# A change to a kernel

A Trainium2 kernel in raw Bass. Each change is traced through the code before it is run; then its result is given, and at the end why.

## The inputs

From the reference program:

~~~python
D_MODEL = 1024
BATCH = 1
SEQ = 256
DEPTH = 1
DEC_BATCH = 1
DEC_SEQ = 64
PAST_LEN = 256
CHUNK = 64
EPS = 1e-6
MLSTM_HEADS = 4
MLSTM_HEAD_DIM = D_MODEL // MLSTM_HEADS
MLSTM_WIDTH = MLSTM_HEADS * MLSTM_HEAD_DIM
CONV_W = 4
GMLP_GROUPS = 4
GMLP_WIDTH = D_MODEL
GMLP_GROUP_DIM = GMLP_WIDTH // GMLP_GROUPS
GMLP_CHUNK = 128
N_MEM = 256
MEM_HEADS = 4
MEM_HEAD_DIM = D_MODEL // MEM_HEADS
MEM_WIDTH = MEM_HEADS * MEM_HEAD_DIM
N_BRANCH = 3
N_GROUPS = 4
EXPERTS_PER_GROUP = 8
N_EXPERTS = N_GROUPS * EXPERTS_PER_GROUP
TOP_K = 2
D_EXPERT = 256
IN_COLS = 4 * MLSTM_WIDTH + 2 * MLSTM_HEADS + 2 * GMLP_WIDTH + MEM_WIDTH + N_BRANCH * D_MODEL
kernel_name = "hybrid_mlstm_gmlp_memattn_hmoe_step"
~~~

The reference program's inputs, by name, type and shape:

~~~text
x_prompt: float32 [1, 256, 1024]
x_sample: float32 [1, 64, 1024]
mem_prompt: float32 [1, 256, 1024]
cache_mem_k: float32 [1, 1, 256, 4, 256]
cache_mem_v: float32 [1, 1, 256, 4, 256]
state_mlstm_C: float32 [1, 1, 4, 256, 256]
state_mlstm_n: float32 [1, 1, 4, 256]
state_mlstm_m: float32 [1, 1, 4]
state_mlstm_conv: float32 [1, 1, 3, 2048]
norm_mix_g: float32 [1, 1024]
w_in: float32 [1, 1024, 10248]
mlstm_i_b: float32 [1, 4]
mlstm_f_b: float32 [1, 4]
mlstm_conv_w: float32 [1, 4, 2048]
mlstm_conv_b: float32 [1, 2048]
mlstm_norm_g: float32 [1, 1024]
gmlp_norm_g: float32 [1, 1024]
gmlp_norm_b: float32 [1, 1024]
gmlp_w_s: float32 [1, 4, 128, 128]
gmlp_b_s: float32 [1, 4, 128]
mem_norm_g: float32 [1, 1024]
w_mem_k: float32 [1, 1024, 1024]
w_mem_v: float32 [1, 1024, 1024]
w_br_mlstm: float32 [1, 1024, 1024]
w_br_gmlp: float32 [1, 1024, 1024]
w_br_mem: float32 [1, 1024, 1024]
w_out: float32 [1, 1024, 1024]
norm_moe_g: float32 [1, 1024]
w_router_group: float32 [1, 1024, 4]
b_router_group: float32 [1, 4]
w_router_expert: float32 [1, 1024, 32]
b_router_expert: float32 [1, 32]
w_exp_gate: float32 [1, 32, 1024, 256]
w_exp_up: float32 [1, 32, 1024, 256]
w_exp_down: float32 [1, 32, 256, 1024]
norm_final_g: float32 [1024]
~~~

## The kernel

This version passes the check below. Parts that the changes do not touch are left out, as marked.

~~~python
import numpy as np
from contextlib import ExitStack
import concourse.bass as bass
from concourse import mybir
FP32 = mybir.dt.float32
FP32R = mybir.dt.float32r
I32 = mybir.dt.int32
U32 = mybir.dt.uint32
ALU = mybir.AluOpType
ACT = mybir.ActivationFunctionType
AX = mybir.AxisListType
D = 1024
KC = D // 128
TP, TS = 256, 64
T = TP + TS
TILES = [(0, 128), (128, 128), (256, 64)]
H, HD = 4, 256
CW = 4
NMEM = 256
G, EPG, DE = 4, 8, 256
E = G * EPG
GW = EPG + 2
EPS = 1e-6
QSCALE = HD ** -0.5
RING = 2
UW = 2048
RAWW = (CW - 1) + TP + (CW - 1) + TS
SRAW = CW - 1 + TP
CONVW = RAWW - (CW - 1)
WTW = TP + 128 + TS
SLOTS = 128
LEVELS = -(-T // SLOTS)
NS = 7
STREAM = []
# ... lines 35 to 39 left out
NU = len(STREAM)
AT = {what: u for u, what in enumerate(STREAM)}
ROWS_AT = {5: 1, 9: 2, 17: 3}
NO_ROW = 512
QK0, V0, O0, I0, F0, U0, GV0, MQ0, GATE0 = 0, 2048, 3072, 4096, 4100, 4104, 5128, 6152, 7176
RES_ORDER = ((0, 1, 2), (0, 1, 2), (0, 1, 2), (2, 0, 1))
P_MIX, P_MEM, P_MOE, P_HN, P_CW, P_CB, P_ALL = 0, 8, 16, 24, 32, 96, 112
def make_steps():
    units, steps = [], []
    def step(kind, *args, ring="ms", eng="D", **kw):
        steps.append(dict(kind=kind, args=args, ring=ring, eng=eng, **kw))
    def unit(*what):
        units.append(what)
        return len(units) - 1
# ... lines 54 to 113 left out
    def event():
        if events:
            f, h = events.pop(0)
            f(h)
# ... lines 118 to 122 left out
    def branch_out(b, w, ev=lambda: None):
        for u in range(4):
            ng = unit("w_in", GATE0 + b * D + u * 256)
            nb = unit(w, u * 256)
            for c in (2 * u, 2 * u + 1):
                step("gate", b, c, ring="pj", eng="A", unit=ng, last=c % 2 == 1)
            for c in (2 * u, 2 * u + 1):
                step("br", b, c, ring="pj", eng="D", unit=nb, last=c % 2 == 1)
                ev()
# ... lines 132 to 168 left out
STEPS, UNITS = make_steps()
NBANK = {"pj": 4, "ms": 4, "hx": 3}
_seen = {("pj", "A"): 0, ("pj", "D"): 0, ("ms", "A"): 0, ("ms", "D"): 0, ("hx", "A"): 0, ("hx", "D"): 0}
_ring_steps = {"pj": [], "ms": [], "hx": []}
_by_name = {}
# ... lines 174 to 181 left out
def build_kernel(nc, ins, outs):
    I, O = ins, outs
    ctx = ExitStack()
    with ctx:
        def sb(name, shape, dt=FP32):
            return ctx.enter_context(nc.sbuf_tensor(name, shape, dt))
        def sem(name):
            return ctx.enter_context(nc.semaphore(name))
        place = [0]
        ARENA = 48544
        ARENA_AT = 229344 - 4 * ARENA
        arena = nc.alloc_sbuf_tensor_at("arena", [128, ARENA], FP32, offset=ARENA_AT, align_bytes=32)
        def rounded(name, off, *dims):
            return nc.alloc_sbuf_tensor_at(name, [128, *dims], FP32R, offset=ARENA_AT + 4 * off, align_bytes=32)
        def at(off, *dims):
            n = int(np.prod(dims))
            assert off + n <= ARENA, (off, n)
            v = arena[:, off:off + n]
            if len(dims) == 2:
                v = v.rearrange("p (a b) -> p a b", b=dims[1])
            elif len(dims) == 3:
                v = v.rearrange("p (a b c) -> p a b c", b=dims[1], c=dims[2])
            elif len(dims) == 4:
                v = v.rearrange("p (a b c d) -> p a b c d", b=dims[1], c=dims[2], d=dims[3])
            return v
        def region(n):
            place[0] += n
            return place[0] - n
        x_tm = at(region(3 * D), 3, D)
        XN0 = region(2 * KC * T)
        xn_r = rounded("xn_r", XN0, 2, KC, T)
        XS = region(3 * D)
        xs_tm = at(XS, 3, D)
        h_tm = at(XS, 3, D)
        R_IG, R_F, R_AB, R_EX, R_LF, R_BC, R_A, R_M, R_MM = range(9)
# ... lines 217 to 232 left out
        mnT = at(Q0 + 2 * D + KC * T, KC, NMEM)
        u_r = rounded("u_r", Q0 + 3 * D, 2, KC, T)
        off = [Q0 + 16 * T]
        def take(*dims):
            v = at(off[0], *dims)
            off[0] += int(np.prod(dims))
            return v
        sT = take(2, WTW)
        c1p = take(2, HD + 2)
        c1s = take(2, HD + 2)
        assert off[0] <= Q0 + 16 * T + 4 * RAWW + 2 * CONVW
        gv_tm = at(Q0, 3, D)
        place[0] += -place[0] % 8
        B0 = place[0]
        off[0] = B0
        memk = take(2, D)
        memv = take(2, D)
# ... lines 250 to 258 left out
        wif = at(B0 + 6 * D + H * 128 + 392, KC, 128)
        off[0] = B0
        gn_g, gn_b = at(B0, D), at(B0 + D, D)
        mix_r = rounded("mix_r", B0, 2, KC, T)
        v_tm = take(3, H, HD + 2)
        oT = take(KC, T)
# ... lines 265 to 267 left out
        C0 = take(2, 2, HD + 2)
        mixT = take(KC, T)
        sg = take(2, T)
        assert off[0] <= ARENA and off[0] - B0 >= 0, off[0]
        MIX0 = B0 + 3 * H * (HD + 2) + KC * T + 3 * HD + 2 * 2 * TS + 2 * 2 * (HD + 2)
        pair_v = rounded("pair_v", MIX0, KC, 2, TS)
        pair_gv = rounded("pair_gv", Q0 + 3 * D, KC, 2, TS)
        pair_mix = rounded("pair_mix", MIX0, KC, 2, TS)
        hnT = at(B0 + 2 * KC * T, KC, T)
        SLOT_AT = (BR0, XN0, Q0, Q0 + 2 * UW, SP0 + 2 * UW, RING0, B0 + 2 * UW)
        w_r = [rounded(f"w_r{k}", o, 2, UW) for k, o in enumerate(SLOT_AT)]
        raw_w = [at(o + UW, UW) for o in SLOT_AT]
        hid = at(SP0 + 2 * D + G * 384, 2, DE)
        hidT = rounded("hidT", XN0 + 2 * UW, 2, 2, 2, 128)
        sgh = at(Q0 + 4 * UW, 2, DE)
        assert Q0 + 4 * UW + 2 * DE <= B0
        xrow = at(XS, 3, D)
        squares = x_tm
        xg = [rounded(f"xg{k}", B0 + k * 2 * KC * SLOTS, KC, 2, SLOTS) for k in range(2)]
        og = rounded("og", B0 + 2 * KC * G * SLOTS, 3, G, SLOTS)
        off[0] = B0 + 2 * KC * G * SLOTS + 3 * G * SLOTS
        pone_r = rounded("pone_r", off[0], 2, 3, G * GW)
        take(2, 3, G * GW)
        weights = take(3, G * GW)
        one = [take(3, E) for _ in range(2)]
        pone = [take(3, E) for _ in range(2)]
        key = take(3, G)
        cand = take(3, G + 1)
        first = take(3, 1)
        gmax, emax, elog = take(3, 8), take(3, 8), take(3, 8)
        ohg = take(3, G)
        masked = take(3, G, EPG)
        gid = take(3, 1)
        sel2 = take(3, 2)
        eid = take(3, 2)
        expo = take(3, G + 1)
        esum = take(3, 1)
        pw = take(3, 2)
        lg = take(3, G + E)
        assert off[0] <= ARENA, off[0]
        ident = sb("ident", [128, 128])
        iota = sb("iota", [128, E])
        slotno = sb("slotno", [128, SLOTS])
        iog = sb("iog", [128, 3, G])
        before = sb("before", [128, 128])
        onesr = sb("onesr", [4, TP])
        ones128 = sb("ones128", [128, 128])
        prT = sb("prT", [128, P_ALL])
        stT = sb("stT", [128, 56])
# ... lines 317 to 354 left out
        x_rows = nc.dram_tensor("x_rows", (T, D), FP32, kind="Internal").ap()
        pj = ctx.enter_context(nc.psum_tensor("pj", [128, 4, 512], FP32))
        ms = ctx.enter_context(nc.psum_tensor("ms", [128, 4, 512], FP32))
        BANKS = {"pj": pj, "ms": ms, "hx": ms}
# ... lines 359 to 367 left out
        ready = {"pj": sem("pj_ready"), "ms": sem("ms_ready"), "hx": sem("hx_ready")}
# ... lines 369 to 391 left out
        s_lgx, s_lge, s_route, s_pone = sem("router_arg"), sem("router_exp"), sem("routed"), sem("expert_weights_split")
        s_tokid, s_rows = sem("token_numbers"), sem("x_rows_written")
# ... lines 394 to 403 left out
        m_row, m_rowT, m_xgh, m_xgl = [sem(f"slot_rows_loaded{k}") for k in range(G)], sem("slot_rows_T"), sem("slot_x_high"), sem("slot_x_rest")
# ... lines 405 to 414 left out
        NPJ, NMS = len(_ring_steps["pj"]), len(_ring_steps["ms"])
        def done(*name):
            s = _by_name[name]
            return freed[s["ring"], s["eng"]], s["evacuated"]
        def until(engine, semaphore, value):
            if not isinstance(value, int) or value > 0:
                engine.wait_ge(semaphore, value)
        def loaded(lv, u):
            return m_full[u % NS], 32 * (u // NS + 1) + 32 * len(range(u % NS, NU, NS)) * lv
        def bank_of(s):
            return BANKS[s["ring"]][:, s["at"] % NBANK[s["ring"]], :]
        @block.sync
        def _(sp):
# ... lines 428 to 434 left out
            def load_unit(lv, u):
                x, part = STREAM[u]
                if isinstance(lv, int) and u < NS:
                    if u == 0:
                        sp.wait_ge(*done("br", 0, 7))
                    elif u == 1:
                        sp.wait_ge(*done("gate", 1, 7))
                    elif u == 2:
                        sp.wait_ge(*done("br", 1, 7))
                        sp.wait_ge(s_gvout, 16)
                    elif u == 4:
                        for j, i in enumerate(RES_ORDER[3]):
                            t0, n = TILES[i]
                            sp.wait_ge(*done("res", 3, i))
                            sp.dma_start(x_rows[t0:t0 + n, :], x_tm[0:n, i, :]).then_inc(s_rows, 16)
                        sp.wait_ge(ready["pj"], NPJ)
                    elif u == 5:
                        sp.wait_ge(u_lo, len(UNITS))
# ... lines 453 to 505 left out
        def _(pe):
            mm, tr = nc.tensor.matmul, nc.tensor.transpose
            def project(s, out_rows, out_cols, pairs):
                for k, (l, r) in enumerate(pairs):
                    last = mm(bank_of(s)[0:out_rows, 0:out_cols], l, r, start=k == 0, stop=k == len(pairs) - 1)
                return last
            def keep_busy(count):
                for _ in range(count):
                    mm(pj[:, 1, 0:128], ident[:, :], ident[:, :], start=True, stop=True)
            PARTS = ((0, 0), (0, 1), (1, 0))
            def project_samples(s, x_s, w):
                for k in range(KC):
                    for q in range(2):
                        last = mm(bank_of(s)[:, 0:256], x_s[:, k, :, :], w[:, q, k, :], start=k + q == 0, stop=k == KC - 1 and q == 1)
                return last
            def project_parts(s, out_rows, out_cols, pairs):
                return project(s, out_rows, out_cols, [pairs(k, p, q) for k in range(KC) for p, q in PARTS])
            for s in STEPS:
                kind, a = s["kind"], s["args"]
                if kind == "logits":
                    c, = a
                    if c == 0:
                        pe.wait_ge(s_par3, 16 * 4)
                    pe.wait_ge(*done("hnT", c))
                    for i, (t0, n) in enumerate(TILES):
                        last = mm(ms[0:n, 3, i * 64:i * 64 + G + E], hnT[:, c, t0:t0 + n], wr[:, c, :], start=c + i == 0, stop=c == KC - 1, skip_group_check=True)
                    if c == KC - 1:
                        last.then_inc(s_logits, 1)
                        keep_busy(4)
                if s["ring"] is None:
                    continue
                if s["at"] >= NBANK[s["ring"]]:
                    prev = _ring_steps[s["ring"]][s["at"] - NBANK[s["ring"]]]
                    pe.wait_ge(freed[s["ring"], prev["eng"]], prev["evacuated"])
                elif s["ring"] == "hx":
                    for e in "AD":
                        pe.wait_ge(freed["ms", e], _seen["ms", e])
                b = bank_of(s)
                if s["ring"] == "pj":
                    n = s["unit"]
                    if n:
                        pe.wait_ge(u_lo, n + 1)
                    w = unit_r[n % RING][:, :, :].rearrange("p a (k n) -> p a k n", n=256)
                if kind in ("mq", "qk", "o", "u", "gate", "br"):
                    c = a[-1]
                    src = xn_r
# ... lines 552 to 562 left out
                elif kind in ("memk", "memv"):
# ... lines 564 to 566 left out
                    for k in range(KC):
# ... lines 568 to 570 left out
                        for m, (p, q) in enumerate(PARTS):
                            last = mm(b[:, 0:256], mn_r[:, p, k, a[1] * 128:a[1] * 128 + 128], w[:, q, k, :], start=k + m == 0, stop=k == KC - 1 and m == 2)
                elif kind in ("v", "gv"):
                    t0, n = TILES[a[1]]
# ... lines 575 to 680 left out
                elif kind == "num":
# ... lines 682 to 686 left out
                    if i == 0:
                        last = mm(b[:, 0:w1], st[:, 0:128], v_tm[:, 0, h, 0:w1], start=True, stop=True)
                    elif i == 1:
                        mm(b[:, 0:w1], st[:, 128:256], v_tm[:, 0, h, 0:w1], start=True, stop=False)
                        last = mm(b[:, 0:w1], st[:, 256:384], v_tm[:, 1, h, 0:w1], start=False, stop=True)
                    else:
                        pe.wait_ge(s_c0[h % 2], 16 * (h // 2 + 1))
                        pe.wait_ge(s_c0n, max(h, 1))
                        mm(b[0:64, 0:w1], st[0:64, 384:448], v_tm[0:64, 2, h, 0:w1], start=True, stop=False)
                        for dk in range(2):
                            last = mm(b[0:64, 0:w1], qpT[:, h % 2, dk, :], C0[:, h % 2, dk, 0:w1], start=False, stop=dk == 1)
                elif kind == "c1":
                    h, seq, dk = a
                    pe.wait_ge(*done("kt", h, seq))
                    w1 = HD + 1
                    if seq == 0:
                        for i in range(2):
                            last = mm(b[:, 0:w1], kw[:, i, dk * 128:dk * 128 + 128], v_tm[:, i, h, 0:w1], start=i == 0, stop=i == 1)
                    else:
                        last = mm(b[:, 0:w1], kw[0:64, 2, dk * 128:dk * 128 + 128], v_tm[0:64, 2, h, 0:w1], start=True, stop=True)
                elif kind == "nT":
                    pe.wait_ge(s_ncol, 2 * H)
# ... lines 709 to 715 left out
                elif kind == "sp":
                    c, = a
                    g = c // 2
                    pe.wait_ge(s_gnd, 3)
                    pe.wait_ge(s_wsT, 1)
                    for i, (t0, n) in enumerate(TILES):
                        last = mm(b[:, t0:t0 + n], gv_tm[:, i, c * 128:c * 128 + 128], wsT[:, g, 0:n], start=True, stop=True)
                elif kind == "hnT":
                    c, = a
                    for i in RES_ORDER[c // 2]:
                        t0, n = TILES[i]
                        pe.wait_ge(*done("res", c // 2, i))
                        last = tr(b[:, t0:t0 + n], x_tm[0:n, i, c * 128:(c + 1) * 128], ident[0:n, 0:n])
                elif kind == "ranks":
                    pe.wait_ge(s_route, 1)
                    ohc = ohg.rearrange("p i g -> p (i g)")
                    mm(b[:, 0:3 * G], before[:, :], ohc, start=True, stop=False)
                    mm(b[:, G:3 * G], ones128[:, :], ohc[:, 0:2 * G], start=False, stop=False)
                    last = mm(b[:, 2 * G:3 * G], ones128[:, :], ohc[:, 0:G], start=False, stop=True)
                elif kind == "totals":
                    for i in range(3):
                        last = mm(b[:, 0:G], ones128[:, :], ohg[:, i, :], start=i == 0, stop=i == 2)
                last.then_inc(ready[s["ring"]], 1)
                if kind == "totals":
                    keep_busy(2)
            def slot_tokens(lv):
                until(pe, m_xgl, 2 * G * lv)
                if isinstance(lv, int):
                    pe.wait_ge(s_tokid, 1)
                for g in range(G):
                    pe.wait_ge(m_onehot, G * lv + g + 1)
                    b = pj[:, 0, :] if g else ms[:, 3, :]
                    for i in range(3):
                        last = mm(b[:, 2 * g:2 * g + 2], og[:, i, g, :], tokid[:, i, :], start=i == 0, stop=i == 2)
                    if g in (0, G - 1):
                        last.then_inc(m_slot, 1)
            def slot_rows_T(lv, g):
                if g == 0:
                    until(pe, m_yadd, 2 * G * lv)
                else:
                    pe.wait_ge(m_xgl, 2 * (G * lv + g))
                if g == 1:
                    for e in "AD":
                        pe.wait_ge(freed["hx", e], _seen["hx", e])
                pe.wait_ge(m_row[g], 16 * lv + 16)
                banks = pj if g == 0 else ms
                cols_of = xrow[:, g % 3, :].rearrange("s (p k) -> s k p", k=KC)
                for half in range(2):
                    for k in range(4):
                        last = tr(banks[:, 2 + half, k * 128:(k + 1) * 128], cols_of[:, 4 * half + k, :], ident[:, :])
                    last.then_inc(m_rowT, 1)
            def slot_weights(lv):
                pe.wait_ge(s_pone, 1)
                until(pe, m_htl, E * lv)
                for g in range(G):
                    for part in range(2):
                        for i in range(3):
                            cs = slice(g * GW, (g + 1) * GW)
                            last = mm(ms[:, 0, cs], og[:, i, g, :], pone_r[:, part, i, cs],
                                      start=g + part + i == 0, stop=part + i == 3, skip_group_check=True)
                last.then_inc(m_comb, 1)
            def gate_up(lv, x, part):
# ... lines 778 to 791 left out
                for j, (k, xp, wp) in enumerate(order):
                    if x % EPG == 0 and j < 8 and wp == 0:
                        pe.wait_ge(m_xgh, KC * (G * lv + g) + k0 + k + 1)
                    if x % EPG == 0 and j == 8:
                        pe.wait_ge(m_xgl, 2 * (G * lv + g) + (1 if part == "A" else 2))
                    last = mm(pj[:, x % 2, :].rearrange("p (h n) -> p h n", h=2), xg[g % 2][:, k0 + k, xp, :], w[:, wp, k, :, :],
                              start=k0 + j == 0, stop=k0 == 4 and j == 11)
                last.then_inc(m_used, 1)
            def hidden_T(lv, x):
                pe.wait_ge(m_hid, E * lv + x + 1)
                until(pe, m_htl, E * lv + x - 1)
                if x < 2:
                    pe.wait_ge(m_combined, lv + 1)
                for c in range(2):
                    last = tr(ms[:, x % 2, c * 128:c * 128 + 128], hid[:, x % 2, c * 128:c * 128 + 128], ident[:, :])
                last.then_inc(m_ht, 1)
            def down(lv, x):
# ... lines 809 to 816 left out
                for half in range(2):
                    order = [(c, xp, wp) for c in range(2) for xp, wp in PARTS]
                    if x == E - 1:
                        order = [(c, 0, wp) for c in range(2) for wp in range(2)] + [(c, 1, 0) for c in range(2)]
                    for j, (c, xp, wp) in enumerate(order):
                        if x == E - 1 and half == 0 and j == 4:
                            pe.wait_ge(m_htl, E * lv + x + 1)
                        last = mm(pj[:, 2 + half, :], hidT[:, x % 2, xp, c, :], w_r[u % NS][:, wp, c * D + half * 512:c * D + half * 512 + 512],
                                  start=e == 0 and j == 0, stop=e == EPG - 1 and j == 5)
                    if half == 0 and e == EPG - 1:
                        last.then_inc(m_yhalf, 1)
                last.then_inc(m_used, 1)
            def level(lv):
                slot_tokens(lv)
                if isinstance(lv, int):
                    keep_busy(9)
                slot_rows_T(lv, 0)
                for x in range(E):
                    g, e = x // EPG, x % EPG
                    gate_up(lv, x, "A")
                    if x == 0:
                        slot_weights(lv)
                    if x:
                        hidden_T(lv, x - 1)
                    gate_up(lv, x, "B")
                    if x:
                        down(lv, x - 1)
                    if x in ROWS_AT:
                        slot_rows_T(lv, ROWS_AT[x])
                hidden_T(lv, E - 1)
                down(lv, E - 1)
# ... lines 848 to 857 left out
        def _(act):
            af = nc.scalar.activation
            chained = [0]
            def link(ins):
                chained[0] += 1
                ins.then_inc(achain, 1)
                act.wait_ge(achain, chained[0])
# ... lines 865 to 873 left out
            def unit_first_part(n):
                act.wait_ge(unit_full[n % RING], 16 * (n // RING + 1))
                if n >= RING:
                    act.wait_ge(ready["pj"], _last_use[n - RING] + 1)
                af(unit_r[n % RING][:, 0, :], ringw[:, n % RING, :], ACT.Copy).then_inc(u_hi, 1)
            def first_unit_high(half, signal):
                cs = slice(half * (UW // 2), half * (UW // 2) + UW // 2)
                af(unit_r[0][:, 0, cs], ringw[:, 0, cs], ACT.Copy).then_inc(signal, 1)
            def memory_squares(i):
                af(xs_tm[:, i, :], mem_tm[:, i, :], ACT.Square, accum_out=ssx[:, 3 + i:4 + i]).then_inc(s_ss, 1)
            def unit_high(lv, u):
                act.wait_ge(*loaded(lv, u))
                af(w_r[u % NS][:, 0, :], raw_w[u % NS], ACT.Copy).then_inc(m_hi, 1)
            def sample_gelu(u):
                act.wait_ge(*done("gv", u, 2))
                g_ = gv_tm[0:TS, 2, u * 256:u * 256 + 256]
                af(g_, g_, ACT.Gelu_apprx_tanh).then_inc(s_gelu, 1)
            def silu(c):
                act.wait_ge(s_conv, c + 1)
                af(qkT[:, c, 0:TP], cvb[:, c % 2, 0:TP], ACT.Silu)
                af(qkT[:, c, TP:T], cvb[:, c % 2, SRAW:SRAW + TS], ACT.Silu).then_inc(s_silu, 1)
            for s in STEPS:
                kind, a = s["kind"], s["args"]
                mine = s["ring"] and s["eng"] == "A"
                if mine:
                    b, free = bank_of(s), freed[s["ring"], "A"]
                    act.wait_ge(ready[s["ring"]], s["at"] + 1)
                if kind == "memnorm":
                    for i in range(2):
# ... lines 903 to 964 left out
                elif kind == "av":
                    h, which = a
                    t0, n = (0, TP) if which == 0 else (TP, TS)
                    act.wait_ge(ready["ms"], s["at"] + 1)
                    af(br_r[:, 0, 2 * h:2 * h + 2, t0:t0 + n], bank_of(s)[:, 0:2 * n].rearrange("p (a t) -> p a t", t=n), ACT.Copy).then_inc(s_avh, 1)
                elif kind == "qk":
                    c, = a
# ... lines 972 to 990 left out
                elif kind == "v":
                    u, i = a
                    n = TILES[i][1]
                    if i == 2:
                        act.wait_ge(ready["pj"], s["at"] + 1)
                    af(v_tm[0:n, i, u, 0:HD], bank_of(s)[0:n, 0:HD], ACT.Copy).then_inc(s_top if i == 2 else free, 1)
                elif kind == "cvT":
                    af(cvs[:, a[0], :], b[0:48, 0:128], ACT.Copy).then_inc(free, 1)
# ... lines 999 to 1028 left out
                elif kind == "gv":
                    u, i = a
                    n = TILES[i][1]
                    if i == 2:
                        act.wait_ge(ready["pj"], s["at"] + 1)
                        af(gv_tm[0:n, i, u * 256:u * 256 + 256], bank_of(s)[0:n, 0:256], ACT.Copy).then_inc(s_top, 1)
                    else:
                        af(gv_tm[0:n, i, u * 256:u * 256 + 256], b[0:n, 0:256], ACT.Gelu_apprx_tanh).then_inc(free, 1)
# ... lines 1037 to 1099 left out
            def slot_x_high(lv, g):
                if g >= 2:
                    act.wait_ge(m_used, NU * lv + AT[EPG * (g - 1) - 1, "B"] + 1)
                if g == 0 and isinstance(lv, int):
                    act.wait_ge(s_gpk, 16)
                banks = pj if g == 0 else ms
                for half in range(2):
                    act.wait_ge(m_rowT, 2 * (G * lv + g) + half + 1)
                    for j in range(4):
                        k = 4 * half + j
                        af(xg[g % 2][:, k, 0, :], banks[:, 2 + half, j * SLOTS:(j + 1) * SLOTS], ACT.Copy, scale=gpk[:, k:k + 1]).then_inc(m_xgh, 1)
            def silu_gate(lv, x):
                act.wait_ge(m_used, NU * lv + AT[x, "B"] + 1)
                until(act, m_hid, E * lv + x - 1)
                if x == 0:
                    act.wait_ge(m_combined, lv + 1)
                af(sgh[:, x % 2, :], pj[:, x % 2, 0:DE], ACT.Silu, scale=comb[:, x // EPG, EPG:EPG + 1]).then_inc(m_silu, 1)
            def hidden_high(lv, x):
                act.wait_ge(m_ht, E * lv + x + 1)
                if x >= 2:
                    act.wait_ge(m_used, NU * lv + AT[x - 2, "D"] + 1)
                af(hidT[:, x % 2, 0, :, :].rearrange("p a b -> p (a b)"), ms[:, x % 2, 0:DE], ACT.Copy).then_inc(m_hth, 1)
            def group_squares(lv, g):
                if isinstance(lv, int):
                    act.wait_ge(s_rows, 48)
                for half in range(2):
                    act.wait_ge(m_yadd, 2 * (G * lv + g) + half + 1)
                    af(squares[:, g % 3, half * 512:half * 512 + 512], xrow[:, g % 3, half * 512:half * 512 + 512], ACT.Square, scale=D ** -0.5, accum_out=ssx[:, 2 * g + half:2 * g + half + 1]).then_inc(m_gss, 1)
            def group_deviation(lv, g):
                act.wait_ge(m_gvar, G * lv + g + 1)
                af(sd[:, g:g + 1], var[:, g:g + 1], ACT.Sqrt).then_inc(m_gsd, 1)
            def level(lv):
                slot_x_high(lv, 0)
                unit_high(lv, 4)
                for x in range(1, E + 1):
                    g, e = x // EPG, x % EPG
                    silu_gate(lv, x - 1)
                    if x == E:
                        if isinstance(lv, int):
                            act.wait_ge(s_sd, 5)
                        af(sd[:, 23:24], var[:, 23:24], ACT.Sqrt)
                    if x + 1 < E:
                        unit_high(lv, AT[x + 1, "A"])
                    if g and e == 2:
                        group_squares(lv, g - 1)
                    elif g and e == 4:
                        group_deviation(lv, g - 1)
                    if x - 1 in ROWS_AT:
                        slot_x_high(lv, ROWS_AT[x - 1])
                    hidden_high(lv, x - 1)
                    if x + 1 < E:
                        unit_high(lv, AT[x + 1, "B"])
                    if x < E:
                        unit_high(lv, AT[x, "D"])
                group_squares(lv, G - 1)
                group_deviation(lv, G - 1)
                act.wait_ge(m_grs, 4 * (G * lv + G))
                act.wait_ge(m_ygain, lv + 1)
                y_ = xrow[:, (G - 1) % 3, 0:512]
                af(y_, y_, ACT.Copy, scale=rs[:, G - 1:G]).then_inc(m_yfin, 1)
# ... lines 1160 to 1168 left out
        def _(dve):
            v = nc.vector
            chained = [0]
            def link(ins):
                chained[0] += 1
                ins.then_inc(dchain, 1)
                dve.wait_ge(dchain, chained[0])
            def refine(k, c0, c1, signal=None):
                dve.wait_ge(s_sd, k)
                link(v.reciprocal(rs[:, c0:c1], sd[:, c0:c1]))
                link(v.tensor_tensor(nt[:, c0:c1], rs[:, c0:c1], rs[:, c0:c1], ALU.mult))
                link(v.tensor_tensor(nt[:, c0:c1], nt[:, c0:c1], var[:, c0:c1], ALU.mult))
                link(v.tensor_scalar(nt[:, c0:c1], nt[:, c0:c1], -0.5, 1.5, ALU.mult, ALU.add))
                last = v.tensor_tensor(rs[:, c0:c1], rs[:, c0:c1], nt[:, c0:c1], ALU.mult)
                if signal is None:
                    link(last)
                else:
                    last.then_inc(signal, 1)
            def group_variance(lv, g):
                dve.wait_ge(m_gss, 2 * (G * lv + g) + 2)
                v.tensor_scalar(var[:, g:g + 1], ssx[:, 2 * g:2 * g + 1], ssx[:, 2 * g + 1:2 * g + 2], EPS, ALU.add, ALU.add).then_inc(m_gvar, 1)
                dve.wait_ge(m_gvar, G * lv + g + 1)
                v.tensor_scalar(var[:, G + g:G + g + 1], var[:, g:g + 1], -0.5, None, ALU.mult).then_inc(m_grs, 1)
            def group_scale(lv, g):
                r, q = rs[:, g:g + 1], nt[:, g:g + 1]
                n = 4 * (G * lv + g) + 1
                dve.wait_ge(m_gsd, G * lv + g + 1)
                v.reciprocal(r, sd[:, g:g + 1]).then_inc(m_grs, 1)
                dve.wait_ge(m_grs, n + 1)
                v.scalar_tensor_tensor(q, r, var[:, G + g:G + g + 1], r, ALU.mult, ALU.mult).then_inc(m_grs, 1)
                dve.wait_ge(m_grs, n + 2)
                v.scalar_tensor_tensor(r, q, 1.5, r, ALU.add, ALU.mult).then_inc(m_grs, 1)
                dve.wait_ge(m_grs, n + 3)
# ... lines 1202 to 1206 left out
            def token_onehots(g0, g1):
                for g in range(g0, g1):
                    v.tensor_tensor(og[:, :, g, :], slotno[:, :].unsqueeze(1).to_broadcast([128, 3, SLOTS]),
                                    key[:, :, g:g + 1].to_broadcast([128, 3, SLOTS]), ALU.is_equal).then_inc(m_onehot, 1)
            def slot_index(lv, k):
                dve.wait_ge(m_slot, 2 * lv + k + 1)
                if k == 0:
                    v.tensor_copy(slot_token[:, 0:1], ms[:, 3, 0:1]).then_inc(m_index, 1)
                else:
                    v.tensor_copy(slot_token[:, 1:G], pj[:, 0, 0:2 * G].rearrange("p (g a) -> p g a", a=2)[:, 1:G, 0]).then_inc(m_index, 1)
            def output_rows():
                v.tensor_scalar(slot_out[:, 0:1], ms[:, 3, 1:2], float(NO_ROW), None, ALU.add).then_inc(m_outrow, 1)
                v.tensor_scalar(slot_out[:, 1:G], pj[:, 0, 0:2 * G].rearrange("p (g a) -> p g a", a=2)[:, 1:G, 1], float(NO_ROW), None, ALU.add).then_inc(m_outrow, 1)
            def slot_x_rest(lv, g):
                if g == 0 and isinstance(lv, int):
                    dve.wait_ge(s_gpk, 16)
                banks = pj if g == 0 else ms
                for half in range(2):
                    dve.wait_ge(m_xgh, KC * (G * lv + g) + 4 * half + 4)
                    for j in range(4):
                        k = 4 * half + j
                        ins = v.scalar_tensor_tensor(xg[g % 2][:, k, 1, :], banks[:, 2 + half, j * SLOTS:(j + 1) * SLOTS], gpk[:, k:k + 1], xg[g % 2][:, k, 0, :],
                                                     ALU.mult, ALU.subtract)
                    ins.then_inc(m_xgl, 1)
            def unit_second_part(n):
                dve.wait_ge(u_hi, n + 1)
                v.tensor_tensor(unit_r[n % RING][:, 1, :], ringw[:, n % RING, :], unit_r[n % RING][:, 0, :], ALU.subtract).then_inc(u_lo, 1)
            def rest(dst, x, high, count, value, signal):
                dve.wait_ge(count, value)
                v.tensor_tensor(dst, x, high, ALU.subtract).then_inc(signal, 1)
            def unit_rest(lv, u):
                dve.wait_ge(m_hi, NU * lv + u + 1)
                v.tensor_tensor(w_r[u % NS][:, 1, :], raw_w[u % NS], w_r[u % NS][:, 0, :], ALU.subtract).then_inc(m_lo, 1)
            def conv(c):
                dve.wait_ge(*done("qk", c))
                link(v.tensor_copy(raw[:, c % 4, SRAW:SRAW + CW - 1], stT[:, 0:48].rearrange("p (j c) -> p c j", c=16)[:, c, :]))
                r, o = raw[:, c % 4, :], cvb[:, c % 2, :]
                for j in range(CW - 1):
                    ins = v.scalar_tensor_tensor(o, r[:, j:j + CONVW], prT[:, P_CW + 16 * j + c:P_CW + 16 * j + c + 1], o, ALU.mult, ALU.add)
                    if j < CW - 2:
                        link(ins)
                ins.then_inc(s_conv, 1)
            def heads_rest(i):
                t0, n = TILES[i]
                rest(br_r[:, 1, :, t0:t0 + n], oT[:, :, t0:t0 + n], br_r[:, 0, :, t0:t0 + n], s_hTh, i + 1, s_hTl)
            for s in STEPS:
                kind, a = s["kind"], s["args"]
                mine = s["ring"] and s["eng"] == "D"
                if (mine and kind != "router") or kind == "sc":
                    b, free = bank_of(s), freed[s["ring"], "D"]
                    dve.wait_ge(ready[s["ring"]], s["at"] + 1)
                if kind == "memnorm":
                    dve.wait_ge(s_ss, 2)
# ... lines 1260 to 1336 left out
                elif kind == "sc":
                    h, which = a
                    n, w = (128, 2) if which == 0 else (64, 1)
                    i0 = 0 if which == 0 else 2
                    v.tensor_reduce(nmx[0:n, h, i0:i0 + w], b[0:n, 0:w * 256].rearrange("p (a m) -> p a m", m=256), axis=AX.X, op=ALU.max, negate=True).then_inc(s_nmx, 1)
                elif kind == "probs":
                    h, which = a
# ... lines 1344 to 1451 left out
                elif kind == "sp":
# ... lines 1453 to 1460 left out
                    v.tensor_tensor(spb[:, 0:TP].rearrange("p (i t) -> p i t", t=128), b[:, 0:TP].rearrange("p (i t) -> p i t", t=128),
                                    bsb[:, g:g + 1, :].to_broadcast([128, 2, 128]), ALU.add)
                    v.tensor_tensor(spb[:, TP:T], b[:, TP:T], bsb[:, g, 0:TS], ALU.add).then_inc(free, 1)
                    dve.wait_ge(*done("sp", c))
# ... lines 1465 to 1467 left out
                elif kind == "br":
                    br, c = a
                    dve.wait_ge(*done("gate", br, c))
                    k = 8 * (2, 0, 1).index(br) + c
                    if br == 2:
# ... lines 1473 to 1492 left out
                        unit_rest(0, 1)
                elif kind == "hnT" and a[0] % 2:
                    c, = a
                    v.tensor_scalar(hnT[:, c, :], b[:, 0:T], prT[:, P_MOE + c:P_MOE + c + 1], None, ALU.mult).then_inc(free, 1)
                elif kind == "moe_var":
                    dve.wait_ge(s_ss, 5 + 12)
                    link(v.tensor_reduce(ssx[:, 20:23], sq[:, :, :], axis=AX.X, op=ALU.add))
                    v.tensor_scalar(var[:, 20:23], ssx[:, 20:23], 1.0 / D, EPS, ALU.mult, ALU.add).then_inc(s_var, 1)
                elif kind == "moe_norm":
                    refine(5, 20, 23)
                    dve.wait_ge(s_par3, 16 * 4)
                elif kind == "logits" and a[0] == 0:
                    v.memset(lg[64:128, 2, :], 0.0)
                    link(v.memset(cand, 0.5))
                    dve.wait_ge(s_const, 2)
                    v.tensor_copy(tokid[:, :, :], tokf[:, :, :]).then_inc(s_tokid, 1)
                elif kind == "lgt":
                    dve.wait_ge(s_logits, 1)
                    for i, (t0, n) in enumerate(TILES):
                        ins = v.scalar_tensor_tensor(lg[0:n, i, :], ms[0:n, 3, i * 64:i * 64 + G + E], rs[0:n, 20 + i:21 + i], wrb[0:n, :], ALU.mult, ALU.add)
                    ins.then_inc(s_lgT, 1)
                    dve.wait_ge(s_lgT, 1)
                    link(v.tensor_reduce(gmax[:, :, 0:1], lg[:, :, 0:G], axis=AX.X, op=ALU.max))
                    link(v.tensor_tensor(cand[:, :, 0:G], lg[:, :, 0:G], gmax[:, :, 0:1].to_broadcast([128, 3, G]), ALU.is_equal))
                    dve.wait_ge(s_const, 2)
                    link(v.tensor_tensor(cand[:, :, 0:G], cand[:, :, 0:G], iog[:, :, :], ALU.mult))
                    link(v.tensor_reduce(first, cand, axis=AX.X, op=ALU.max))
                    v.tensor_tensor(ohg, cand[:, :, 0:G], first.to_broadcast([128, 3, G]), ALU.is_equal).then_inc(s_route, 1)
                elif kind == "ranks":
                    ins = v.scalar_tensor_tensor(key, b[:, 0:3 * G].rearrange("p (i g) -> p i g", g=G), 1.0, ohg, ALU.add, ALU.mult)
                    ins.then_inc(free, 1)
                    dve.wait_ge(*done("ranks"))
                    token_onehots(0, 2)
                    slot_index(0, 0)
                    token_onehots(2, G)
                    v.tensor_tensor(expo[:, :, 0:G], lg[:, :, 0:G], gmax[:, :, 0:1].to_broadcast([128, 3, G]), ALU.subtract)
                    dve.wait_ge(s_route, 1)
                    for i in range(3):
                        ins = v.tensor_tensor(masked[:, i, :, :], lg[:, i, G:].rearrange("p (g e) -> p g e", e=EPG), ohg[:, i, :].unsqueeze(2).to_broadcast([128, G, EPG]), ALU.mult)
                    link(ins)
                    link(v.tensor_reduce(elog, masked.rearrange("p i g e -> p i e g"), axis=AX.X, op=ALU.add))
                    for i in range(3):
                        ins = v.max(emax[:, i, :], elog[:, i, :])
# ... lines 1536 to 1538 left out
                    output_rows()
                elif kind == "totals":
                    link(v.tensor_reduce(cnt[:, 0:1], b[0:1, 0:G], axis=AX.X, op=ALU.max))
                    v.tensor_copy(cnt[:, 3:4], cnt[:, 0:1]).then_inc(free, 1)
# ... lines 1543 to 1549 left out
                    link(ins)
                    v.tensor_scalar(gid, first, -1.0, 2.0 * G, ALU.mult, ALU.add)
                    link(v.tensor_copy(sel2, eidx[:, :, 0:2]))
                    link(v.scalar_tensor_tensor(eid, gid.to_broadcast([128, 3, 2]), float(EPG), sel2, ALU.mult, ALU.add))
                    for k in range(2):
                        ins = v.tensor_tensor(one[k], iota[:, 0:E].unsqueeze(1).to_broadcast([128, 3, E]), eid[:, :, k:k + 1].to_broadcast([128, 3, E]), ALU.is_equal)
                    link(ins)
                    dve.wait_ge(s_lge, 1)
# ... lines 1558 to 1561 left out
                    link(v.tensor_tensor(pw[:, :, 1:2], pw[:, :, 0:1], expo[:, :, G:G + 1], ALU.mult))
                    link(v.tensor_tensor(pw, pw, rs[:, 20:23].unsqueeze(2).to_broadcast([128, 3, 2]), ALU.mult))
                    for k in range(2):
                        ins = v.tensor_tensor(pone[k], one[k], pw[:, :, k:k + 1].to_broadcast([128, 3, E]), ALU.mult)
                    link(ins)
                    wide = weights.rearrange("p i (g e) -> p i g e", e=GW)
# ... lines 1568 to 1577 left out
            def hidden(lv, x):
                dve.wait_ge(m_silu, E * lv + x + 1)
                until(dve, m_ht, E * lv + x - 1)
                v.scalar_tensor_tensor(hid[:, x % 2, :], pj[:, x % 2, DE:2 * DE], comb[:, x // EPG, x % EPG:x % EPG + 1], sgh[:, x % 2, :], ALU.mult, ALU.mult).then_inc(m_hid, 1)
            def hidden_rest(lv, x):
                dve.wait_ge(m_hth, E * lv + x + 1)
                v.tensor_tensor(hidT[:, x % 2, 1, :, :].rearrange("p a b -> p (a b)"), ms[:, x % 2, 0:DE], hidT[:, x % 2, 0, :, :].rearrange("p a b -> p (a b)"),
                                ALU.subtract).then_inc(m_htl, 1)
            def y_add(lv, g, half):
                if half == 0:
                    dve.wait_ge(m_yhalf, G * lv + g + 1)
                else:
                    dve.wait_ge(m_used, NU * lv + AT[EPG * g + EPG - 1, "D"] + 1)
                x_ = xrow[:, g % 3, half * 512:half * 512 + 512]
                v.tensor_tensor(x_, x_, pj[:, 2 + half, :], ALU.add).then_inc(m_yadd, 1)
            def level(lv):
                slot_x_rest(lv, 0)
                for u in range(2, 5):
                    unit_rest(lv, u)
                dve.wait_ge(m_comb, lv + 1)
                v.tensor_copy(comb[:, :, :].rearrange("p g e -> p (g e)"), ms[:, 0, 0:G * GW]).then_inc(m_combined, 1)
                dve.wait_ge(m_combined, lv + 1)
                for x in range(1, E + 1):
                    g, e = x // EPG, x % EPG
                    hidden(lv, x - 1)
                    if g and e == 1:
                        y_add(lv, g - 1, 0)
                        y_add(lv, g - 1, 1)
                    elif g and e == 3:
                        group_variance(lv, g - 1)
                    elif g and e == 5:
                        group_scale(lv, g - 1)
                        if g == 1 and isinstance(lv, int):
                            dve.wait_ge(s_nfg, 16)
                        y_ = xrow[:, (g - 1) % 3, :]
                        v.scalar_tensor_tensor(y_, y_, rs[:, g - 1:g], nf_g[:, :], ALU.mult, ALU.mult).then_inc(m_yfin, 1)
                    if x + 1 < E:
                        unit_rest(lv, AT[x + 1, "A"])
                    if x - 1 in ROWS_AT:
                        slot_x_rest(lv, ROWS_AT[x - 1])
                    hidden_rest(lv, x - 1)
                    if x + 1 < E:
                        unit_rest(lv, AT[x + 1, "B"])
                    if x < E:
                        unit_rest(lv, AT[x, "D"])
                y_add(lv, G - 1, 0)
                y_add(lv, G - 1, 1)
                y_ = xrow[:, (G - 1) % 3, :]
                dve.wait_ge(m_gss, 2 * (G * lv + G - 1) + 1)
                v.tensor_tensor(y_[:, 0:512], y_[:, 0:512], nf_g[:, 0:512], ALU.mult).then_inc(m_ygain, 1)
                group_variance(lv, G - 1)
                group_scale(lv, G - 1)
                v.scalar_tensor_tensor(y_[:, 512:D], y_[:, 512:D], rs[:, G - 1:G], nf_g[:, 512:D], ALU.mult, ALU.mult).then_inc(m_yfin, 1)
# ... lines 1631 to 1648 left out
        def _(pool):
            g = nc.gpsimd
            pchain = ctx.enter_context(nc.semaphore("pool_chain"))
            chained = [0]
            def link(ins):
                chained[0] += 1
                ins.then_inc(pchain, 1)
                pool.wait_ge(pchain, chained[0])
# ... lines 1657 to 1669 left out
            def pair_samples(dst, x_r):
                for part in range(2):
                    g.tensor_copy(dst[:, :, part, :], x_r[:, part, :, TP:T]).then_inc(s_pair, 1)
            def load_cache_k(h):
                pool.dma_start(cmk[:, h % 2, :, :], I["cache_mem_k"][0, 0, :, h, :].rearrange("(j p) d -> p j d", p=128)).then_inc(s_cachek[h % 2], 16)
            def load_cache_v(h):
                pool.dma_start(cmv[:, h % 2, :, :], I["cache_mem_v"][0, 0, :, h, :].rearrange("(j p) d -> p j d", p=128)).then_inc(s_cachev[h % 2], 16)
            def load_state(h):
                pool.dma_start(C0[:, h % 2, :, 0:HD], I["state_mlstm_C"][0, 0, h].rearrange("(k p) e -> p k e", p=128)).then_inc(s_c0[h % 2], 16)
# ... lines 1679 to 1749 left out
                        load_state(h + 2)
                    elif seq == 1 and h == 2:
                        pool.wait_ge(*done("kt", 2, 1))
                        pool.wait_ge(*done("ss", 2))
                        pair_samples(pair_gv, xn_r)
                elif kind == "nT":
                    pool.wait_ge(*done("nT"))
                    for k, name in enumerate(("mlstm_n_prompt", "mlstm_n_sample")):
                        pool.dma_start(O[name][0, 0].rearrange("h (k p) -> (h k) p", p=128), nrow[2 * H * k:2 * H * k + 2 * H, :]).then_inc(s_nout, 16)
                elif kind == "u" and a[0] == 7:
                    pool.wait_ge(s_gnd, 3)
                    pool.dma_start(O["gmlp_v_sample"][0, 0], gv_tm[0:64, 2, :]).then_inc(s_gvout, 16)
            def gather_rows(lv, k):
                if k < 2:
                    pool.wait_ge(m_index, 2 * lv + k + 1)
                elif k == 3:
                    pool.wait_ge(m_yout[0], 16 * lv + 16)
                pool.indirect_dma_start(xrow[:, k % 3, :], None, x_rows, bass.IndirectOffsetOnAxis(slot_token[:, k:k + 1], 0)).then_inc(m_row[k], 16)
            def rows_out(lv, k):
                pool.wait_ge(m_yfin, (G + 1) * lv + k + (2 if k == G - 1 else 1))
                pool.indirect_dma_start(O["y_rows"], bass.IndirectOffsetOnAxis(slot_out[:, k:k + 1], 0), xrow[:, k % 3, :], None,
                                        bounds_check=T - 1, oob_is_err=False).then_inc(m_yout[k], 16)
            def level(lv):
                for k in range(3):
                    gather_rows(lv, k)
                pool.wait_ge(m_outrow, 2 * lv + 2)
                rows_out(lv, 0)
                gather_rows(lv, 3)
                for k in range(1, G - 1):
                    rows_out(lv, k)
            pool.wait_ge(s_rows, 48)
            pool.wait_ge(ready["pj"], NPJ)
            level(0)
            pool.wait_ge(s_more, 1)
# ... lines 1784 to 1791 left out
INS = ["x_prompt", "x_sample", "mem_prompt", "cache_mem_k", "cache_mem_v", "state_mlstm_C", "state_mlstm_n", "state_mlstm_m", "state_mlstm_conv",
# ... lines 1793 to 1795 left out
OUTS = [("y_rows", (T, D)), ("mem_k_prompt", (1, 1, NMEM, H, HD)), ("mem_v_prompt", (1, 1, NMEM, H, HD)),
# ... lines 1797 to 1799 left out
def kernel(**inputs):
    import concourse.bacc as bacc
    from concourse.bass_utils import run_bass_kernel_spmd
    nc = bacc.Bacc("TRN2", target_bir_lowering=False, num_devices=1)
    arrays, ins, outs = {}, {}, {}
    for name in INS:
        a = np.ascontiguousarray(inputs[name])
        arrays["in_" + name] = a
        ins[name] = nc.dram_tensor("in_" + name, a.shape, mybir.dt.from_np(a.dtype), kind="ExternalInput").ap()
    for name, shape in OUTS:
        outs[name] = nc.dram_tensor("out_" + name, shape, FP32, kind="ExternalOutput").ap()
# ... lines 1811 to 1815 left out
~~~

## The check

Each version is built for the chip and then run in the instruction-level simulator with its race detector on. The run must end, and the outputs must be finite and agree with the reference within bounds. A version can fail by a data race, a semaphore race, a deadlock, NaN or inf, wrong values, a read of memory that it has not written, or a refusal by the build. The simulator fills memory that was never written with NaN and refuses most reads of bytes that still belong to an earlier tile.

## Change 1, to the kernel above

~~~diff
--- before.py
+++ after.py
@@ -280,6 +280,7 @@
         hid = at(SP0 + 2 * D + G * 384, 2, DE)
         hidT = rounded("hidT", XN0 + 2 * UW, 2, 2, 2, 128)
         sgh = at(Q0 + 4 * UW, 2, DE)
+        before_r, ones_r = rounded("before_r", XN0 + 2 * UW, 128), rounded("ones_r", XN0 + 2 * UW + 128, 128)
         assert Q0 + 4 * UW + 2 * DE <= B0
         xrow = at(XS, 3, D)
         squares = x_tm
@@ -288,6 +289,8 @@
         off[0] = B0 + 2 * KC * G * SLOTS + 3 * G * SLOTS
         pone_r = rounded("pone_r", off[0], 2, 3, G * GW)
         take(2, 3, G * GW)
+        ohg_r = rounded("ohg_r", off[0], 3, G)
+        ohg = take(3, G)
         weights = take(3, G * GW)
         one = [take(3, E) for _ in range(2)]
         pone = [take(3, E) for _ in range(2)]
@@ -295,7 +298,6 @@
         cand = take(3, G + 1)
         first = take(3, 1)
         gmax, emax, elog = take(3, 8), take(3, 8), take(3, 8)
-        ohg = take(3, G)
         masked = take(3, G, EPG)
         gid = take(3, 1)
         sel2 = take(3, 2)
@@ -532,7 +534,7 @@
                     if c == KC - 1:
                         last.then_inc(s_logits, 1)
                         keep_busy(4)
-                if s["ring"] is None:
+                if s["ring"] is None or kind == "totals":
                     continue
                 if s["at"] >= NBANK[s["ring"]]:
                     prev = _ring_steps[s["ring"]][s["at"] - NBANK[s["ring"]]]
@@ -728,16 +730,17 @@
                         last = tr(b[:, t0:t0 + n], x_tm[0:n, i, c * 128:(c + 1) * 128], ident[0:n, 0:n])
                 elif kind == "ranks":
                     pe.wait_ge(s_route, 1)
-                    ohc = ohg.rearrange("p i g -> p (i g)")
-                    mm(b[:, 0:3 * G], before[:, :], ohc, start=True, stop=False)
-                    mm(b[:, G:3 * G], ones128[:, :], ohc[:, 0:2 * G], start=False, stop=False)
-                    last = mm(b[:, 2 * G:3 * G], ones128[:, :], ohc[:, 0:G], start=False, stop=True)
-                elif kind == "totals":
-                    for i in range(3):
-                        last = mm(b[:, 0:G], ones128[:, :], ohg[:, i, :], start=i == 0, stop=i == 2)
+                    pe.wait_ge(s_tokid, 1)
+                    ohc = ohg_r[:, :, :].rearrange("p i g -> p (i g)")
+                    mm(b[:, 0:3 * G], before_r[:, :], ohc, start=True, stop=False)
+                    mm(b[:, G:3 * G], ones_r[:, :], ohc[:, 0:2 * G], start=False, stop=False)
+                    last = mm(b[:, 2 * G:3 * G], ones_r[:, :], ohc[:, 0:G], start=False, stop=True)
                 last.then_inc(ready[s["ring"]], 1)
-                if kind == "totals":
-                    keep_busy(2)
+            def totals():
+                s = _by_name["totals",]
+                for i in range(3):
+                    last = mm(bank_of(s)[:, 0:G], ones_r[:, :], ohg_r[:, i, :], start=i == 0, stop=i == 2)
+                last.then_inc(ready["hx"], 1)
             def slot_tokens(lv):
                 until(pe, m_xgl, 2 * G * lv)
                 if isinstance(lv, int):
@@ -829,6 +832,7 @@
             def level(lv):
                 slot_tokens(lv)
                 if isinstance(lv, int):
+                    totals()
                     keep_busy(9)
                 slot_rows_T(lv, 0)
                 for x in range(E):
@@ -1505,6 +1509,9 @@
                     v.memset(lg[64:128, 2, :], 0.0)
                     link(v.memset(cand, 0.5))
                     dve.wait_ge(s_const, 2)
+                    dve.wait_ge(*done("gate", 1, 7))
+                    v.tensor_copy(before_r[:, :], before[:, :])
+                    v.tensor_copy(ones_r[:, :], ones128[:, :])
                     v.tensor_copy(tokid[:, :, :], tokf[:, :, :]).then_inc(s_tokid, 1)
                 elif kind == "lgt":
                     dve.wait_ge(s_logits, 1)
@@ -1517,7 +1524,7 @@
                     dve.wait_ge(s_const, 2)
                     link(v.tensor_tensor(cand[:, :, 0:G], cand[:, :, 0:G], iog[:, :, :], ALU.mult))
                     link(v.tensor_reduce(first, cand, axis=AX.X, op=ALU.max))
-                    v.tensor_tensor(ohg, cand[:, :, 0:G], first.to_broadcast([128, 3, G]), ALU.is_equal).then_inc(s_route, 1)
+                    v.tensor_tensor(ohg_r[:, :, :], cand[:, :, 0:G], first.to_broadcast([128, 3, G]), ALU.is_equal).then_inc(s_route, 1)
                 elif kind == "ranks":
                     ins = v.scalar_tensor_tensor(key, b[:, 0:3 * G].rearrange("p (i g) -> p i g", g=G), 1.0, ohg, ALU.add, ALU.mult)
                     ins.then_inc(free, 1)
@@ -1762,6 +1769,8 @@
             def gather_rows(lv, k):
                 if k < 2:
                     pool.wait_ge(m_index, 2 * lv + k + 1)
+                if k == 1:
+                    pool.wait_ge(m_row[0], 16 * lv + 16)
                 elif k == 3:
                     pool.wait_ge(m_yout[0], 16 * lv + 16)
                 pool.indirect_dma_start(xrow[:, k % 3, :], None, x_rows, bass.IndirectOffsetOnAxis(slot_token[:, k:k + 1], 0)).then_inc(m_row[k], 16)
~~~

### Trace

1. Hunks in order.
 - `before_r, ones_r`: FP32R views of 128 words each at XN0 + 2*UW and XN0 + 2*UW + 128.
 - `ohg_r` and `ohg` share 12 words straight after `pone_r`. The old `ohg` take goes, so `weights` to `elog` move up 12 words.
 - The PE step loop skips "totals", along with its ring wait.
 - "ranks" uses the FP32R operands and adds a wait on `s_tokid`. The old totals branch and `keep_busy(2)` go.
 - `totals()` writes its "hx" bank and increments `ready["hx"]`.
 - `level` calls it after `slot_tokens`, for the integer level only.
 - DVE waits `done("gate", 1, 7)` and writes the two constants before `tokid`.
 - The one-hot compare writes `ohg_r`.
 - Pool `gather_rows` adds a wait on `m_row[0]` at k == 1.

2. Alignment and size of the new views. XN0 = 3*1024 = 3072, so XN0 + 4096 = 7168 words, and the second view starts at 7296. Both are multiples of 8 words. ARENA_AT = 229344 - 194176 = 35168 = 32*1099. `ohg_r` is at B0 + 8192 + 1536 + 240 = B0 + 9968; B0 is rounded to 8, and 9968 = 8*1246. All views sit on 32 bytes. The arena's takes total the same as before, since 12 words moved and none were added.

3. Who else owns words 7168 to 7424? `xn_r` covers 3072 to 8192, so these words lie in its second part. Its last projection readers are the gate matmuls. The order `(2, 0, 1).index(br)` puts branch 1 last, and `done("gate", 1, 7)` means ACT has evacuated that result, which ACT could do only after `ready["pj"]` for the matmuls. The added `dve.wait_ge(*done("gate", 1, 7))` stands before both copies. `load_unit` uses the same condition to reuse XN0, but its raw data ends at XN0 + 2*UW, just below the new views. No overlap.

4. Could `hidT` overwrite the constants while PE still reads them? `hidT` begins at 7168, and slot 0, part 0 is exactly 256 words: both constants. The first writer is `hidden_high(0, 0)`, after `m_ht` >= 1. That increment is on `hidden_T(0, 0)`, which PE issues after `totals()` and `gate_up` of experts 0 and 1. The Trainium skill's TensorE page states that MATMULs start and finish in program order, so the increment covers the totals reads. Level 1 does not call `totals()`, so overwritten constants are never read again.

5. Are the constants complete before PE reads? The increment of `s_tokid` is on the third DVE copy only. The PSUM page of the Trainium skill describes VectorE as a strict FIFO, and these copies depend on nothing from one another; the last one's completion follows the first two. PE "ranks" waits `s_tokid` >= 1 and `s_route` >= 1. The sources `before` and `ones128` are filled on lines left out. The old "ranks" read them with `s_route`, downstream of DVE's `s_const` >= 2, and the new copies also follow that wait; the exact increment is not printed.

6. `ohg_r` to `ohg`. DVE writes the FP32R view, then reads the same bytes as `ohg`. The `key` operation waits on `ready["hx"]` for "ranks", which PE raises only after `s_route`; the `masked` operation has its own `dve.wait_ge(s_route, 1)`. Thus neither read relies on back-to-back DVE order, against which the VectorE page warns. Values 0 and 1 survive rounding, so FP32 and FP32R agree.

7. What previously lived at the moved addresses? From MIX0, `mixT` starts at B0 + 7712 and covers 2560 words; `sg` covers 10272 to 10912. The new `ohg_r`, 9968 to 9980, falls in `mixT` column 7. It is written in "lgt" after `s_logits`; logits follow `hnT`, which follows every "res", which consumed the mix. `cand` moves from 10484 to 10496, still inside `sg`. Its memset comes in the logits step after the "br" steps; the readers of `sg` are finished by then. `elog` now ends where `masked` begins, at 10586, its old address. No new lifetime conflict shows.

8. FP32R legality. Both operands of every altered matmul are FP32R: 128 by 128 stationary with 12, 8 or 4 moving columns. All outputs stay in one bank. The kernel already uses FP32R `og` and `tokid` with two columns. DVE writes FP32R with a copy and `is_equal`, as it does for those tensors. The low-precision concern also closes by value: counts up to 320 are accumulated in FP32 PSUM.

9. Accumulation in "ranks". The first matmul starts on columns 0 to 12; the others add to 4..12 and 8..12. Flags are unchanged. `totals()` starts once and accumulates three times, in its own bank.

10. The removed ring wait. "hx" holds eight `hnT` steps at 0..7, "ranks" at 8 and "totals" at 9. Bank 9 % 3 = 0, whose previous user is step 6, `hnT` c = 6. Does anything still wait for that ACT evacuation? PE's logits loop executes `pe.wait_ge(*done("hnT", c))` for c = 6 before reaching the level. Closed. Afterwards `slot_weights` is the next writer of ms bank 0, and waits `s_pone`, set in DVE's routing work after its reads of the totals bank, as far as the partly omitted section shows.

11. Does moving totals create a cycle? In DVE "ranks", one-hots 0 and 1 raise `m_onehot` to 2; `slot_index(0, 0)` waits `m_slot` >= 1, which PE gives after group 0. DVE then makes one-hots 2 and 3; PE completes `slot_tokens` and sets `m_slot` to 2. PE proceeds to `totals()` without another wait and sets `ready["hx"]` to 10. DVE's later totals step waits for exactly 10. PE next waits for row gather 0, which depends on `m_index` from `slot_index(0, 0)`, not on totals. No cycle.

12. Neighbouring banks. Slot tokens use ms bank 3 and pj bank 0; totals uses ms bank 0; `keep_busy(9)` uses pj bank 1. DVE reading token results therefore does not meet the totals writes. `slot_rows_T` for g = 1 waits all "hx" frees, totals included, before reusing ms 2 and 3.

13. Pool branch logic. k = 0 waits `m_index` 1; k = 1 waits `m_index` 2 and `m_row[0]` 16; k = 2 adds nothing; k = 3 still reaches the `elif` for `m_yout[0]`. At level 1, `m_row[0]` is required to reach 32, supplied by that level's gather 0. Only gather 0 increments it, 16 each time, so waiting for the full count is sound. Gather 0 does not depend on gather 1.

14. Weighing. The riskiest access is the pair of constants placed in dead `xn_r` words and later overwritten by `hidT`; `dve.wait_ge(*done("gate", 1, 7))` closes the start and `m_ht` the end. The dropped ring wait is covered by the logits wait. The remaining uncertainty is in omitted arena placements and constant setup. The forecast is a pass.

Verdict before the run: it passes the check (chance of passing: 86 in 100).

### Result

The version read memory that it had not written, or went out of bounds.

~~~text
RuntimeError: Attempt to read data for sbuf tensor arena_49 (id: 6) accessed memory that's potentially conflicting with
  - ohg_r_74 (line 195, 
~~~

## Trying a fix

The message refuses a read through tensor `arena_49` of bytes held by `ohg_r_74`. Its line 195 belongs to `ohg_r`: it is the allocation inside `rounded`. The message is cut there and names no reader. In "lgt" DVE writes the one-hot through `ohg_r`, but `ohg = take(3, G)` is still an arena view of the same 12 words. The "ranks" operation for `key` is the next printed reader through `ohg`, then the `masked` products. Waits are present, but the name is wrong; the change's `ohg` line sets it off. Every read after the write must go through `ohg_r`. Making `ohg` an access pattern of `ohg_r` mends both readers, and likely any left-out one, while an unnamed `take(3, G)` keeps the space. `before_r` and `ones_r` are read only under their own names.

~~~diff
--- before.py
+++ after.py
@@ -291,5 +291,6 @@
         take(2, 3, G * GW)
         ohg_r = rounded("ohg_r", off[0], 3, G)
-        ohg = take(3, G)
+        ohg = ohg_r[:, :, :]
+        take(3, G)
         weights = take(3, G * GW)
         one = [take(3, E) for _ in range(2)]
~~~

Writer, matmuls and DVE readers now share the tensor `ohg_r`, so no arena read meets its bytes. Shapes, offsets, the arena total and all semaphore counts stay. DVE already mixes FP32 and FP32R inputs in `unit_rest` and `slot_x_rest`, and 0 and 1 are exact. The risks are a left-out use of `ohg` that needs FP32, or a race in the moved totals or the reused `xn_r` words that this early stop hid. Both look small. Chance of passing: 87 in 100.

The patched version passed the check.

The run confirms that reading the one-hot through `ohg_r` lets the whole version pass; it was not run on a chip. The patch only quiets the check: `ohg` names the same 12 words, and the printed waits, addresses and values are as before. It gives up no part of the change and no overlap. The printed code shows no other place to mend. The added `m_row[0]` wait and the move of `totals()` were not tested alone.

## Why change 1 failed

The deciding rule comes from the stated check and the message: most reads, the DVE reads of `ohg` here among them, must go through the tensor that last wrote the bytes. Equal addresses do not satisfy it. The original kernel wrote and read `ohg` through `arena`, which protected these lines.

Only the checker objects. `s_route` and `ready["hx"]` order the write before the reads. By the code a chip would read the same bytes; not run there.

The trace in hindsight. Step 6 went wrong. It noted "DVE writes the FP32R view, then reads the same bytes as `ohg`", and closed on order and on "Values 0 and 1 survive rounding, so FP32 and FP32R agree". It assumed that sharing bytes made sharing names harmless. Step 1 had already recorded that `ohg_r` and `ohg` share 12 words.

The printed code was enough to see it: `rounded` calls `nc.alloc_sbuf_tensor_at` and makes a new tensor, while `take` returns a slice of `arena`.

Step 4 is loose: before `hidden_T(0, 0)` only the "A" part of expert 1 has been issued, although its order conclusion stands. Step 9 is loose too: `totals()` issues three matmuls, of which the first starts the sum and only two add to it. The sums in steps 2 and 7 recount correctly. The trace named no second fault, and the run showed none.

To carry over. When a change adds a second tensor over bytes of an existing arena view, list every reader of the old name and check that the last write before it went through that same tensor, even where address, order and value agree.
